# A change to a kernel

A Trainium2 kernel in Tile for eight cores. Each change is traced through the code before it is run; then its result is given, and at the end why.

## The inputs

From the reference program:

~~~python
D_MODEL = 1024
BATCH = 1
SEQ = 1024
DEPTH = 1
GLA_HEADS = 4
GLA_DK = 64
GLA_DV = 128
GLA_KEY = GLA_HEADS * GLA_DK
GLA_VAL = GLA_HEADS * GLA_DV
GLA_RANK = 16
GLA_TAU = 16.0
GLA_CHUNK = 64
SGU_HEADS = 4
SGU_CHUNK = 128
SGU_W = 512
SGU_DH = SGU_W // SGU_HEADS
CONV_GROUPS = 4
CONV_W = 512
CONV_K = 3
N_BRANCH = 3
D_FF = 2816
FFN_CONV_K = 3
EPS = 1e-6
IN_SPLITS = (GLA_KEY, GLA_KEY, GLA_VAL, GLA_VAL, GLA_RANK, SGU_W, SGU_W, CONV_W, CONV_W, CONV_W, N_BRANCH * D_MODEL)
IN_COLS = 2 * GLA_KEY + 2 * GLA_VAL + GLA_RANK + 2 * SGU_W + 3 * CONV_W + N_BRANCH * D_MODEL
kernel_name = 'hybrid_gla_sgu_shortconv_convffn'
_first_inputs = setup_float32
_narrow_inputs = setup_float32
~~~

The reference program's inputs, by name, type and shape, before any split over the cores:

~~~text
x: bfloat16 [1, 1024, 1024]
norm_mix: bfloat16 [1, 1024]
w_in: bfloat16 [1, 1024, 7184]
gla_w_alpha: bfloat16 [1, 16, 256]
gla_b_alpha: bfloat16 [1, 256]
gla_norm: bfloat16 [1, 512]
gla_w_out: bfloat16 [1, 512, 1024]
sgu_ln_g: bfloat16 [1, 512]
sgu_ln_b: bfloat16 [1, 512]
sgu_ws: bfloat16 [1, 4, 128, 128]
sgu_bs: bfloat16 [1, 4, 128]
sgu_w_out: bfloat16 [1, 512, 1024]
conv_w: bfloat16 [1, 3, 512]
conv_w_out: bfloat16 [1, 512, 1024]
w_o: bfloat16 [1, 1024, 1024]
norm_ffn: bfloat16 [1, 1024]
ffn_w_up: bfloat16 [1, 1024, 5632]
ffn_conv_w: bfloat16 [1, 3, 5632]
ffn_conv_b: bfloat16 [1, 5632]
ffn_w_down: bfloat16 [1, 2816, 1024]
norm_final: bfloat16 [1024]
~~~

## The kernel

This version passes the check below.

~~~python
import ml_dtypes
import numpy as np
import concourse.bass as bass
from concourse import mybir
BF = mybir.dt.bfloat16
F32 = mybir.dt.float32
AF = mybir.ActivationFunctionType
ALU = mybir.AluOpType
AX = mybir.AxisListType
GROUPS = [list(range(8))]
EPS = 1e-6
DFF = 2816
XS = set("xt junk junk2".split())
EARLY = set("""xh wgt2 wgt1 wgt0 wvs wqk wsu wcc wcx wcb wg hT v_t gv_t a_t gjunk aT q_b k_b
k_s q_s k_e q_m kT scm mx u_b cc_b pcv t1 t2 t3 th sg vn x_b0 x_b1 x_b2""".split())
MID = set("x_g0 x_g1 x_g2 sta cs sp eb enb osq sgr".split())
LATE = set("wdn ub x_a cw mg sq h2 xn fj fo".split())
FC = 352
FT = (128, 128, 96)
def input_shard_spec():
    h = ("core_b", "hbm")
    return {
        "gla_w_alpha": (None, None, h),
        "gla_b_alpha": (None, h),
        "gla_norm": (None, h),
        "sgu_ln_g": (None, h),
        "sgu_ln_b": (None, h),
        "sgu_ws": (None, h, None, None),
        "sgu_bs": (None, h, None),
        "conv_w": (None, None, h),
    }
def kernel(tc, ins, outs):
    nc = tc.nc
    V, S, P, T, G = nc.vector, nc.scalar, nc.gpsimd, nc.tensor, nc.sync
    x = ins["x"][0]
    w_in = ins["w_in"][0].rearrange("(k p) c -> p k c", p=128)
    out = outs[0][0]
    vpid = V.partition_id()
    vhf4 = V.snap((vpid // 4) * 4)
    vhd = V.snap(vpid % 4)
    with tc.sbuf_pool(name="sb", bufs=1) as sb, \
            tc.sbuf_pool(name="dy", bufs=1) as dy, \
            tc.psum_pool(name="pa", bufs=5) as pa, \
            tc.psum_pool(name="pb", bufs=3) as pb:
        offs = {}
        pos_x, pos_e, pos_m, pos_l = [0], [20480], [0], [0]
        def at(cnt, shape, dt, name):
            n = int(np.prod(shape[1:])) * (2 if dt == BF else 4)
            t = dy.tile(shape, dt, name=name, offset=cnt[0])
            offs[name] = cnt[0]
            cnt[0] += (n + 31) // 32 * 32
            return t
        def st(shape, dt, name):
            if name in XS:
                return at(pos_x, shape, dt, name)
            if name in EARLY:
                return at(pos_e, shape, dt, name)
            if name in MID:
                return at(pos_m, shape, dt, name)
            if name.rstrip("012345") in LATE:
                return at(pos_l, shape, dt, name)
            return sb.tile(shape, dt, name=name)
        def big(name):
            return pa.tile([128, 512], F32, name=name, tag="A")
        def sml(shape, dt, name):
            return pb.tile(shape, dt, name=name, tag="B")
        r_st = st([128, 8, 8], F32, "r_st")
        r_sm = st([64, 8, 128], BF, "r_sm")
        r_b = [st([128, 8, 64], BF, f"r_b{b}") for b in range(3)]
        r_g = [st([128, 8, 128], BF, f"r_g{b}") for b in range(3)]
        r_h = [[st([128, 8, 256], BF, f"r_h{h}{q}") for q in range(2)] for h in range(2)]
        r_a = [st([128, 8, 192], BF, f"r_a{h}") for h in range(2)]
        r_o = [st([128, 8, 512], BF, f"r_o{h}") for h in range(2)]
        shared = [r_st, r_sm, *r_b, *r_g, *r_h[0], *r_h[1], *r_a, *r_o]
        scr = st([128, 4], F32, "scr")
        V.memset(scr[:], 1.0)
        ones = st([128, 128], BF, "ones")
        V.memset(ones[:], 1.0)
        eye = np.eye(128, dtype=np.float32)
        up = np.triu(np.ones((128, 128), np.float32))
        blk = up.copy()
        blk[0:64, 64:128] = 0
        cst_d = nc.inline_tensor(np.concatenate([eye, up, blk], 1).astype(ml_dtypes.bfloat16), name="cst_d")
        cst = st([128, 384], BF, "cst")
        nmx = st([128, 8], BF, "nmx")
        with nc.allow_non_contiguous_dma(reason="one column of scales"):
            S.dma_start(out=nmx[:], in_=ins["norm_mix"][0].rearrange("(k p) -> p k", p=128))
        S.dma_start(out=cst[:], in_=cst_d[:, :])
        ident, upper, cmask = cst[:, 0:128], cst[:, 128:256], cst[:, 256:384]
        S.activation(scr[:, 1:2], scr[:, 0:1], AF.Sqrt)
        wout = [st([128, 4, 1024], BF, f"wo_{b}") for b in range(3)]
        def wout_load(b, q):
            nme = ("gla_w_out", "sgu_w_out", "conv_w_out")[b]
            src = ins[nme][0].rearrange("(k p) c -> p k c", p=128)
            load(out=wout[b][:, 2 * q:2 * q + 2, :], in_=src[:, 2 * q:2 * q + 2, :])
        depth, loads = 3, []
        def load(**kw):
            d = G.dma_start(**kw)
            if len(loads) >= depth:
                tc.add_manual_dep(d.ins, loads[-depth].ins.name, mybir.DependencyInfo(
                    mybir.DependencyClass.Sync, mybir.DependencyReason.DATA), reason="queue depth")
            loads.append(d)
            return d
        pid = G.partition_id()
        hf = G.snap(pid // 4)
        hd = G.snap(pid % 4)
        xt = st([128, 4, 1024], BF, "xt")
        for i in range(4):
            load(out=xt[:, i, :], in_=x[bass.ds(hf * 512 + 128 * i, 128), :])
        xh = st([2, 1024], BF, "xh")
        wgt = [st([128, 8, 256], BF, f"wgt{b}") for b in range(3)]
        def wgt_load(b):
            load(out=wgt[b][:], in_=w_in[:, :, bass.ds(hd * 256 + 4112 + 1024 * b, 256)])
        def wload(name, off):
            t = st([128, 8, 128], BF, name)
            load(out=t[:], in_=w_in[:, :, bass.ds(hd * 128 + off, 128)])
            return t
        wgt_load(2)
        wvs = st([128, 8, 272], BF, "wvs")
        wqk = st([128, 8, 128], BF, "wqk")
        load(out=wvs[:, :, 0:128], in_=w_in[:, :, bass.ds(hd * 128 + 512, 128)])
        load(out=wvs[:, :, 128:256], in_=w_in[:, :, bass.ds(hd * 128 + 2064, 128)])
        load(out=wvs[:, :, 256:272], in_=w_in[:, :, 1536:1552])
        load(out=wqk[:, :, 0:64], in_=w_in[:, :, bass.ds(hd * 64, 64)])
        load(out=wqk[:, :, 64:128], in_=w_in[:, :, bass.ds(hd * 64 + 256, 64)])
        wcc = wload("wcc", 3088)
        wcx = wload("wcx", 3600)
        wcb = wload("wcb", 2576)
        wsu = wload("wsu", 1552)
        wg = wload("wg", 1024)
        wgt_load(1)
        wgt_load(0)
        hfm_d = nc.inline_tensor(np.repeat(np.array([0, 0, 0, 0, 1, 1, 1, 1], np.float32)[:, None], 128, 1), name="hfm_d")
        hfm = st([128, 1], F32, "hfm")
        load(out=hfm[:], in_=hfm_d[bass.ds(pid, 1), :].rearrange("a p -> p a"))
        xo = st([128, 1024], BF, "xo")
        load(out=xo[0:64, :], in_=x[bass.ds(pid * 64, 64), :])
        load(out=xo[64:128, :], in_=x[bass.ds(pid * 64 + 512, 64), :])
        for b in (2, 1, 0):
            for q in range(2):
                wout_load(b, q)
        wo = st([128, 8, 1024], BF, "wo")
        src = ins["w_o"][0].rearrange("(k p) c -> p k c", p=128)
        for q in range(4):
            load(out=wo[:, 2 * q:2 * q + 2, :], in_=src[:, 2 * q:2 * q + 2, :])
        gF = st([128, 512], BF, "gF")
        for q in range(2):
            load(out=gF[64 * q:64 * q + 64, :], in_=ins["norm_final"][512 * q:512 * q + 512].partition_broadcast(64))
        wup = st([128, 8, 704], BF, "wup")
        src = ins["ffn_w_up"][0].rearrange("(k p) c -> p k c", p=128)
        for gv in range(2):
            load(out=wup[:, :, FC * gv:FC * gv + FC], in_=src[:, :, bass.ds(pid * FC + DFF * gv, FC)])
        rmask = st([64, 8, 64], BF, "rmask")
        V.memset(rmask[:], 1.0)
        V.memset(rmask[:, :, 0:1], 0.0)
        ones8 = st([64, 8], F32, "ones8")
        V.memset(ones8[:], 1.0)
        mhalf = st([128, 4], F32, "mhalf")
        V.memset(mhalf[:], -0.5)
        with tc.collective(replica_groups=GROUPS, shared_outs=[t[:] for t in shared], sems=16) as cc, \
                tc.manual_schedule(engines={mybir.EngineType.PE, mybir.EngineType.Activation, mybir.EngineType.SP,
                                            mybir.EngineType.Pool, mybir.EngineType.DVE}):
            sems = list(cc.sems)
            def xchg(dst, src_ap, **kw):
                sem = sems.pop(0)
                inc = cc.remote_dma_broadcast_einops(dst, src_ap, remote_sem=sem, **kw)
                cc.wait_inc(sem, inc, acquire=[dst])
            P.dma_start(out=xh[:], in_=x[510:512, :])
            kT = st([128, 4, 2, 64], BF, "kT")
            P.memset(kT[:], 0.0)
            wrm = sml([128, 512], F32, "wrm")
            for i in range(80):
                T.matmul(wrm[:, 0:128], ones[:], ones[:], start=(i == 0), stop=(i == 79))
            pm1 = st([32, 128], BF, "pm1")
            V.memset(pm1[:], 0.0)
            P.dma_start(out=pm1[8:9, :], in_=ins["gla_norm"][:, :])
            P.dma_start(out=pm1[9:10, 0:64], in_=ins["gla_b_alpha"][:, :])
            P.dma_start(out=pm1[10:13, :], in_=ins["conv_w"][0])
            wal = st([16, 64], BF, "wal")
            P.dma_start(out=wal[:], in_=ins["gla_w_alpha"][0])
            ws_t = st([128, 128], BF, "ws_t")
            P.dma_start(out=ws_t[:], in_=ins["sgu_ws"][0, 0])
            bs_t = st([1, 128], BF, "bs_t")
            P.dma_start(out=bs_t[:], in_=ins["sgu_bs"][0])
            P.dma_start(out=pm1[13:14, :], in_=ins["sgu_ln_g"][:, :])
            lnb = st([128, 128], BF, "lnb")
            P.dma_start(out=lnb[:], in_=ins["sgu_ln_b"][0].partition_broadcast(128))
            pm2 = st([32, 128], BF, "pm2")
            V.memset(pm2[:], 0.0)
            ppid = P.partition_id()
            P.dma_start(out=pm2[0:8, :], in_=ins["norm_ffn"][0].rearrange("(k p) -> k p", p=128))
            for gv in range(2):
                for j in range(3):
                    r0 = 8 + (gv * 3 + j) * 4
                    w = FT[j]
                    P.dma_start(out=pm2[r0:r0 + 3, 0:w],
                                in_=ins["ffn_conv_w"][0][:, bass.ds(ppid * FC + DFF * gv + 128 * j, w)])
                    P.dma_start(out=pm2[r0 + 3:r0 + 4, 0:w],
                                in_=ins["ffn_conv_b"][:, bass.ds(ppid * FC + DFF * gv + 128 * j, w)])
            pair = st([128, 128], F32, "pair")
            P.tensor_copy(pair[:], ident[:])
            P.tensor_copy(pair[0:64, 64:128], ident[0:64, 0:64])
            P.tensor_copy(pair[64:128, 0:64], ident[64:128, 64:128])
            ss = st([128, 4], F32, "ss")
            rs = st([128, 4], F32, "rs")
            junk = st([128, 1024], BF, "junk")
            junk2 = st([128, 1024], BF, "junk2")
            hT = st([128, 8, 512], BF, "hT")
            dg = [st([128, 128], BF, f"dg{i}") for i in range(4)]
            def stat(i):
                if i == 2:
                    V.scalar_tensor_tensor(junk2[:], xt[:, i, :], 1.0, xt[:, i, :], ALU.mult, ALU.mult,
                                           accum_out=ss[:, i:i + 1])
                else:
                    S.activation(junk[:], xt[:, i, :], AF.Square, accum_out=ss[:, i:i + 1])
            def root(i):
                S.activation(rs[:, i:i + 1], ss[:, i:i + 1], AF.Sqrt, bias=EPS, scale=1.0 / 1024)
                V.reciprocal(rs[:, i:i + 1], rs[:, i:i + 1])
                V.tensor_scalar(dg[i][:], ident[:], rs[:, i:i + 1], None, ALU.mult)
            def xnorm(i, eng):
                for q in range(2):
                    pt = big(f"pt{i}{q}")
                    for k in range(4):
                        T.matmul(pt[:, 128 * k:128 * k + 128], xt[:, i, 512 * q + 128 * k:512 * q + 128 * k + 128], dg[i][:],
                                 start=(k == 0), stop=(k == 3))
                    dst = hT[:, 4 * q:4 * q + 4, 128 * i:128 * i + 128]
                    if eng[q] == "V":
                        V.tensor_tensor(dst, pt[:].rearrange("p (a b) -> p a b", a=4),
                                        nmx[:, 4 * q:4 * q + 4].unsqueeze(2).to_broadcast([128, 4, 128]), ALU.mult)
                    else:
                        for k in range(4):
                            S.activation(dst[:, k, :], pt[:, 128 * k:128 * k + 128], AF.Copy, scale=nmf[:, 4 * q + k:4 * q + k + 1])
            nmf = st([128, 8], F32, "nmf")
            V.tensor_copy(nmf[:], nmx[:])
            stat(0)
            root(0)
            stat(1)
            root(1)
            stat(2)
            stat(3)
            root(3)
            xnorm(0, "SV")
            root(2)
            xnorm(1, "VV")
            xnorm(3, "SV")
            xnorm(2, "VS")
            hs = st([2, 1], F32, "hs")
            S.activation(junk[0:2, :], xh[:], AF.Square, accum_out=hs[:])
            S.activation(hs[:], hs[:], AF.Sqrt, bias=EPS, scale=1.0 / 1024)
            S.activation(scr[:, 2:3], scr[:, 0:1], AF.Gelu_apprx_tanh)
            V.reciprocal(hs[:], hs[:])
            dgh = st([2, 2], BF, "dgh")
            V.tensor_scalar(dgh[:], ident[0:2, 0:2], hs[:], None, ALU.mult)
            def proj(name, w, lo=0):
                p = big(name)
                for k in range(8):
                    T.matmul(p[:], w[:, k, lo:lo + 128], hT[:, k, :], start=(k == 0), stop=(k == 7))
                return p
            x_g = [None] * 3
            def gates(b, mid=None, mid2=None):
                x_g[b] = st([128, 8, 2, 64], BF, f"x_g{b}")
                for j in range(2):
                    p = proj(f"pg{b}{j}", wgt[b], 128 * j)
                    S.activation(x_g[b][:, :, j, :], p[:].rearrange("p (s t) -> p s t", s=8), AF.Tanh, scale=0.5)
                    if mid and j == 0:
                        mid()
                if mid2:
                    mid2()
                xchg(r_g[b][:], x_g[b][:].rearrange("p s j t -> p s (j t)"), rearrange="R p S f -> S p R f")
            gates(2)
            v_t = st([128, 4, 128], BF, "v_t")
            gv_t = st([128, 4, 128], BF, "gv_t")
            a_t = st([128, 4, 16], BF, "a_t")
            stt = st([128, 2, 4], F32, "stt")
            gjunk = st([128, 128], BF, "gjunk")
            for i in range(4):
                p = big(f"pv{i}")
                for k in range(8):
                    T.matmul(p[:, 0:272], hT[:, k, 128 * i:128 * i + 128], wvs[:, k, :], start=(k == 0), stop=(k == 7))
                V.tensor_copy(a_t[:, i, :], p[:, 256:272])
                V.tensor_copy(v_t[:, i, :], p[:, 0:128])
                S.activation(gv_t[:, i, :], p[:, 128:256], AF.Gelu_apprx_tanh, accum_out=stt[:, 0, i:i + 1])
                V.scalar_tensor_tensor(gjunk[:], gv_t[:, i, :], 1.0, gv_t[:, i, :], ALU.mult, ALU.mult,
                                       accum_out=stt[:, 1, i:i + 1])
            xchg(r_st[:], stt[:].rearrange("p a b -> p (a b)"), repeat="R p f -> S p R f")
            pa_t = sml([16, 512], BF, "pa_t")
            for i in range(4):
                T.transpose(pa_t[:, 128 * i:128 * i + 128], a_t[:, i, :], ident[:])
            aT = st([16, 512], BF, "aT")
            V.tensor_copy(aT[:], pa_t[:])
            pmp = sml([128, 32], BF, "pmp")
            T.transpose(pmp[:], pm1[:], ident[0:32, 0:32])
            prm = st([128, 32], F32, "prm")
            V.tensor_copy(prm[:], pmp[:])
            gnh = st([128, 1], F32, "gnh")
            V.tensor_scalar(gnh[:], prm[:, 8:9], 0.5, None, ALU.mult)
            nba = st([128, 1], F32, "nba")
            V.tensor_scalar(nba[:], prm[:, 9:10], -1.0, None, ALU.mult)
            ph = sml([128, 8, 2], F32, "ph")
            for k in range(8):
                T.matmul(ph[:, k, :], xh[:, 128 * k:128 * k + 128], dgh[:], start=(k == 0), stop=(k == 7))
            hTh = st([128, 8, 2], BF, "hTh")
            V.tensor_tensor(hTh[:], ph[:], nmx[:].unsqueeze(2).to_broadcast([128, 8, 2]), ALU.mult)
            pws = sml([128, 128], BF, "pws")
            T.transpose(pws[:], ws_t[:], ident[:])
            wsT = st([128, 128], BF, "wsT")
            V.tensor_tensor(wsT[:], pws[:], upper[:], ALU.mult)
            pr = sml([128, 128], F32, "pr")
            T.matmul(pr[:], lnb[:], wsT[:], start=True, stop=False)
            T.matmul(pr[:], ones[0:1, :], bs_t[:], start=False, stop=True)
            rmx = st([128, 128], F32, "rmx")
            V.tensor_copy(rmx[:], pr[:])
            pqk = proj("pqk", wqk)
            pz = sml([64, 512], F32, "pz")
            T.matmul(pz[:], wal[:], aT[:], start=True, stop=True)
            sp = st([64, 512], F32, "sp")
            S.activation(sp[:], pz[:], AF.Softplus, bias=nba[0:64, :], scale=-1.0)
            q_b = st([64, 512], BF, "q_b")
            k_b = st([64, 512], BF, "k_b")
            V.tensor_copy(k_b[:], pqk[64:128, :])
            S.activation(q_b[:], pqk[0:64, :], AF.Copy, scale=0.125)
            S.activation(scr[:, 3:4], scr[:, 0:1], AF.Exp)
            cs = st([64, 8, 64], F32, "cs")
            V.tensor_tensor_scan(cs[:].rearrange("p a b -> p (a b)"), rmask[:].rearrange("p a b -> p (a b)"),
                                 sp[:], 0.0, ALU.mult, ALU.add)
            pcu = st([64, 9], F32, "pcu")
            V.memset(pcu[:, 0:1], 0.0)
            V.tensor_tensor_scan(pcu[:, 1:9], ones8[:], cs[:, :, 63], 0.0, ALU.mult, ALU.add)
            eb = st([64, 512], BF, "eb")
            enb = st([64, 512], BF, "enb")
            csf = cs[:].rearrange("p a b -> p (a b)")
            S.activation(enb[:], csf, AF.Exp, scale=1.0 / 16)
            dec = st([64, 8], F32, "dec")
            S.activation(dec[:], cs[:, :, 63], AF.Exp, scale=-1.0 / 16)
            S.activation(eb[:], csf, AF.Exp, scale=-1.0 / 16)
            pex = st([64, 8], F32, "pex")
            S.activation(pex[:], pcu[:, 0:8], AF.Exp, scale=-1.0 / 16)
            phh = sml([128, 2, 2], F32, "phh")
            for q, w in enumerate((wcc, wcx)):
                for k in range(8):
                    T.matmul(phh[:, q, :], w[:, k, :], hTh[:, k, :], start=(q == 0 and k == 0), stop=(q == 1 and k == 7))
            lst = st([128, 8], F32, "lst")
            V.tensor_reduce(lst[:], r_st[:, bass.ds(vhf4, 4), :].rearrange("p r c -> p c r"), AX.X, ALU.add)
            lvr = st([128, 4], F32, "lvr")
            V.tensor_scalar(lst[:], lst[:], 1.0 / 512, None, ALU.mult)
            chh = st([128, 2], F32, "chh")
            V.tensor_scalar(chh[:], phh[:, 0, :], hfm[:, 0:1], None, ALU.mult)
            V.tensor_tensor(lvr[:], lst[:, 0:4], lst[:, 0:4], ALU.mult)
            pcv = st([128, 514], BF, "pcv")
            V.tensor_tensor(pcv[:, 0:2], phh[:, 1, :], chh[:], ALU.mult)
            V.tensor_tensor(lvr[:], lst[:, 4:8], lvr[:], ALU.subtract)
            V.tensor_scalar(lvr[:], lvr[:], 0.0, EPS, ALU.max, ALU.add)
            P.tensor_tensor(lvr[:], lvr[:], mhalf[:], ALU.pow)
            k_s = st([64, 8, 64], BF, "k_s")
            q_s = st([64, 8, 64], BF, "q_s")
            k_e = st([64, 8, 64], BF, "k_e")
            q_m = st([64, 8, 64], BF, "q_m")
            fl = lambda t: t[:].rearrange("p a b -> p (a b)")
            V.tensor_tensor(fl(k_s), k_b[:], enb[:], ALU.mult)
            V.tensor_tensor(k_e[:], k_s[:], dec[:].unsqueeze(2).to_broadcast([64, 8, 64]), ALU.mult)
            V.tensor_tensor(fl(q_s), q_b[:], eb[:], ALU.mult)
            dez = st([64, 8], F32, "dez")
            V.memset(dez[:, 0:1], 0.0)
            V.tensor_copy(dez[:, 1:8], dec[:, 1:8])
            lnm = st([128, 4], F32, "lnm")
            V.scalar_tensor_tensor(lnm[:], lst[:, 0:4], -1.0, lvr[:], ALU.mult, ALU.mult)
            dez_v = dy.tile([64, 64, 8], F32, name="dez_v", offset=offs["wvs"])
            P.tensor_copy(dez_v[:], dez[:].unsqueeze(1).to_broadcast([64, 64, 8]))
            P.tensor_tensor(q_m[:], q_s[:], pex[:].unsqueeze(2).to_broadcast([64, 8, 64]), ALU.mult)
            pcc = proj("pcc", wcc)
            cc_b = st([128, 512], BF, "cc_b")
            S.activation(cc_b[:], pcc[:], AF.Copy)
            pcx = proj("pcx", wcx)
            V.tensor_tensor(pcv[:, 2:514], pcx[:], cc_b[:], ALU.mult)
            t1 = st([128, 512], BF, "t1")
            t2 = st([128, 512], BF, "t2")
            t3 = st([128, 512], BF, "t3")
            S.activation(t1[:], pcv[:, 2:514], AF.Copy, scale=prm[:, 12:13])
            pke = sml([128, 4, 64], BF, "pke")
            for i in range(4):
                T.transpose(pke[:, i, :], k_e[:, 2 * i:2 * i + 2, :].rearrange("p a b -> p (a b)"), ident[0:64, 0:64])
            for p in range(2):
                V.tensor_copy(kT[64 * p:64 * p + 64, :, p, :], pke[64 * p:64 * p + 64, :, :])
            pcb = proj("pcb", wcb)
            pst = [sml([64, 64, 8], F32, f"pst{g}") for g in range(2)]
            sta = st([64, 128, 8], F32, "sta")
            for g in range(2):
                for n in range(8):
                    T.matmul(pst[g][:, :, n], kT[:, n // 2, n % 2, :], v_t[:, n // 2, 64 * g:64 * g + 64],
                             start=(n == 0), stop=(n == 7))
                V.tensor_tensor_scan(sta[:, 64 * g:64 * g + 64, :].rearrange("p v n -> p (v n)"),
                                     dez_v[:].rearrange("p v n -> p (v n)"),
                                     pst[g][:].rearrange("p v n -> p (v n)"), 0.0, ALU.mult, ALU.add)
            s_e = st([64, 128], BF, "s_e")
            V.tensor_copy(s_e[:], sta[:, :, 7])
            xchg(r_sm[:], s_e[:], repeat="R p f -> S p R f")
            vn = st([128, 4, 128], BF, "vn")
            for i in range(4):
                S.activation(vn[:, i, :], gv_t[:, i, :], AF.Identity, bias=lnm[:, i:i + 1], scale=lvr[:, i:i + 1])
            s_b = st([64, 7, 128], BF, "s_b")
            S.activation(s_b[:], sta[:, :, 0:7].rearrange("p v n -> p n v"), AF.Copy)
            psc = big("psc")
            for i in range(4):
                T.matmul(psc[:, 128 * i:128 * i + 128], k_s[:, 2 * i:2 * i + 2, :].rearrange("p a b -> p (a b)"),
                         q_s[:, 2 * i:2 * i + 2, :].rearrange("p a b -> p (a b)"), start=(i == 0), stop=(i == 3))
            V.scalar_tensor_tensor(t2[:], pcv[:, 1:513], prm[:, 11:12], t1[:], ALU.mult, ALU.add)
            V.scalar_tensor_tensor(t3[:], pcv[:, 0:512], prm[:, 10:11], t2[:], ALU.mult, ALU.add)
            x_b = [st([128, 512], BF, f"x_b{b}") for b in range(3)]
            V.tensor_tensor(x_b[2][:], pcb[:], t3[:], ALU.mult)
            def a2a(b):
                xchg(r_b[b][:], x_b[b][:].rearrange("p (s t) -> p s t", s=8), rearrange="R p S t -> S p R t")
            a2a(2)
            psu = proj("psu", wsu)
            u_b = st([128, 512], BF, "u_b")
            S.activation(u_b[:], psu[:], AF.Gelu_apprx_tanh)
            scm = st([128, 4, 128], BF, "scm")
            V.scalar_tensor_tensor(scm[:], psc[:].rearrange("p (a b) -> p a b", a=4), 3.0e38,
                                   cmask[:].unsqueeze(1).to_broadcast([128, 4, 128]), ALU.min, ALU.mult)
            pgo = proj("pgo", wg)
            th = st([128, 512], BF, "th")
            S.activation(th[:], pgo[:], AF.Tanh, scale=0.5)
            pmx = big("pmx")
            for i in range(4):
                T.matmul(pmx[:, 128 * i:128 * i + 128], vn[:, i, :], wsT[:], start=(i == 0), stop=(i == 3))
            mx = st([128, 4, 128], BF, "mx")
            V.scalar_tensor_tensor(mx[:], pmx[:].rearrange("p (a b) -> p a b", a=4), prm[:, 13:14],
                                   rmx[:].unsqueeze(1).to_broadcast([128, 4, 128]), ALU.mult, ALU.add)
            V.tensor_tensor(x_b[1][:], mx[:].rearrange("p a b -> p (a b)"), u_b[:], ALU.mult)
            a2a(1)
            sg = st([128, 512], BF, "sg")
            V.scalar_tensor_tensor(sg[:], th[:], 1.0, pgo[:], ALU.add, ALU.mult)
            gpo = []
            def gla_out():
                smb = st([64, 128], BF, "smb")
                V.tensor_scalar(smb[:].unsqueeze(1), r_sm[:, bass.ds(vhd, 1), :], hfm[0:64, 0:1], None, ALU.mult)
                po = big("po")
                for i in range(4):
                    T.matmul(po[:, 128 * i:128 * i + 128], v_t[:, i, :], scm[:, i, :], start=(i == 0), stop=False)
                for n in range(1, 8):
                    T.matmul(po[:, 64 * n:64 * n + 64], s_b[:, n - 1, :], q_s[:, n, :], start=False, stop=False)
                T.matmul(po[:], smb[:], fl(q_m), start=False, stop=True)
                osq = st([128, 512], BF, "osq")
                S.activation(osq[:], po[:], AF.Square)
                gpo.append(po)
                gpo.append(osq)
            gates(1, gla_out)
            po, osq = gpo
            pos = sml([128, 4], F32, "pos")
            for i in range(4):
                T.matmul(pos[:, i:i + 1], osq[:, 128 * i:128 * i + 128], ones[:, 0:1], start=(i == 0), stop=(i == 3))
            ov = st([128, 4], F32, "ov")
            V.tensor_scalar(ov[:], pos[:], 1.0 / 128, EPS, ALU.mult, ALU.add)
            P.tensor_tensor(ov[:], ov[:], mhalf[:], ALU.pow)
            odg = st([128, 4, 128], BF, "odg")
            for i in range(4):
                V.tensor_scalar(odg[:, i, :], ident[:], ov[:, i:i + 1], None, ALU.mult)
            pxo = sml([128, 8, 128], BF, "pxo")
            for k in range(8):
                T.transpose(pxo[:, k, :], xo[:, 128 * k:128 * k + 128], ident[:])
            xTo = st([128, 8, 128], BF, "xTo")
            S.activation(xTo[:], pxo[:], AF.Copy)
            def mid():
                por = sml([128, 512], F32, "por")
                for i in range(4):
                    T.matmul(por[:, 128 * i:128 * i + 128], ones[:], odg[:, i, :], start=(i == 0), stop=(i == 3))
                sgr = st([128, 512], BF, "sgr")
                V.tensor_tensor(sgr[:], sg[:], por[:], ALU.mult)
                V.scalar_tensor_tensor(x_b[0][:], po[:], gnh[:, 0:1], sgr[:], ALU.mult, ALU.mult)
                a2a(0)
            gates(0, mid)
            S.activation(scr[:, 1:2], scr[:, 0:1], AF.Sqrt)
            pmp2 = sml([128, 32], BF, "pmp2")
            T.transpose(pmp2[:], pm2[:], ident[0:32, 0:32])
            prf = st([128, 32], F32, "prf")
            V.tensor_copy(prf[:], pmp2[:])
            nfb = st([128, 8], BF, "nfb")
            V.tensor_copy(nfb[:], pmp2[:, 0:8])
            py = {}
            mg = {}
            x2, h2w = [], []
            def ymm(h, b):
                p = big(f"py{h}{b}")
                for m in range(8):
                    for d in range(4):
                        T.matmul(p[:, 64 * m:64 * m + 64], wout[b][:, d, 128 * m:128 * m + 128],
                                 r_b[b][:, 4 * h + d, :], start=(m == 0 and d == 0), stop=(m == 7 and d == 3))
                py[h, b] = p
            def gmul(h, b):
                t = st([128, 512], BF, f"mg{h}{b}")
                V.scalar_tensor_tensor(t[:], r_g[b][:, 4 * h:4 * h + 4, :].rearrange("p r f -> p (r f)"), 1.0, py[h, b][:],
                                       ALU.add, ALU.mult)
                mg[h, b] = t
            def madd(h, a, b):
                V.tensor_tensor(mg[h, b][:], mg[h, a][:], mg[h, b][:], ALU.add)
            def womm(h):
                pc = sml([128, 512], F32, f"pc{h}")
                for m in range(8):
                    for k in range(8):
                        T.matmul(pc[:, 64 * m:64 * m + 64], wo[:, k, 128 * m:128 * m + 128],
                                 mg[h, 0][:, 64 * k:64 * k + 64], start=(m == 0 and k == 0), stop=(m == 7 and k == 7))
                xx = st([128, 8, 64], BF, f"x2{h}")
                V.scalar_tensor_tensor(xx[:], pc[:].rearrange("p (a b) -> p a b", a=8), 0.5,
                                       xTo[:, :, 64 * h:64 * h + 64], ALU.mult, ALU.add)
                x2.append(xx)
                sq = st([128, 8, 64], BF, f"sq{h}")
                S.activation(sq[:], xx[:], AF.Square)
                xnn = st([128, 8, 64], BF, f"xn{h}")
                P.tensor_tensor(xnn[:], xx[:], nfb[:].unsqueeze(2).to_broadcast([128, 8, 64]), ALU.mult)
                return sq, xnn
            def normx(h, sq, xnn):
                pn = sml([128, 64], F32, f"pn{h}")
                for k in range(8):
                    T.matmul(pn[:], ones[:], sq[:, k, :], start=(k == 0), stop=(k == 7))
                sd = st([128, 64], F32, f"sd{h}")
                S.activation(sd[:], pn[:], AF.Sqrt, bias=EPS, scale=1.0 / 1024)
                V.reciprocal(sd[:], sd[:])
                t = st([128, 8, 64], BF, f"h2{h}")
                for q in range(2):
                    w = V.tensor_tensor(t[:, 4 * q:4 * q + 4, :], xnn[:, 4 * q:4 * q + 4, :],
                                        sd[:].unsqueeze(1).to_broadcast([128, 4, 64]), ALU.mult)
                    xchg(r_h[h][q][:], t[:, 4 * q:4 * q + 4, :].rearrange("p a b -> p (a b)"), repeat="R p f -> S p R f")
                h2w.append(w)
            ymm(0, 2)
            gmul(0, 2)
            ymm(0, 1)
            gmul(0, 1)
            madd(0, 2, 1)
            ymm(0, 0)
            gmul(0, 0)
            madd(0, 1, 0)
            ymm(1, 2)
            gmul(1, 2)
            a0 = womm(0)
            ymm(1, 1)
            gmul(1, 1)
            madd(1, 2, 1)
            ymm(1, 0)
            gmul(1, 0)
            madd(1, 1, 0)
            normx(0, *a0)
            a1 = womm(1)
            wdn = []
            def second():
                normx(1, *a1)
                S.activation(scr[:, 2:3], scr[:, 0:1], AF.Silu)
                wdn.extend([st([128, 8, 1024], BF, f"wdn{j}") for j in range(3)])
                src = ins["ffn_w_down"][0].rearrange("(r q) n -> q r n", q=FC)
                for q in range(4):
                    for j in range(3):
                        d = load(out=wdn[j][0:FT[j], 2 * q:2 * q + 2, :],
                                    in_=src[128 * j:128 * j + FT[j], 2 * q:2 * q + 2, :])
                        tc.add_manual_dep(d.ins, h2w[1].ins.name, mybir.DependencyInfo(
                            mybir.DependencyClass.Sync, mybir.DependencyReason.DATA), reason="behind the exchange")
            ub = [st([128, 2 + 1024], BF, f"ub{t}") for t in range(6)]
            for t in range(6):
                V.memset(ub[t][:, 0:2], 0.0)
            x_a = [st([128, 3, 512], BF, f"x_a{h}") for h in range(2)]
            V.memset(x_a[0][96:128, 2, :], 0.0)
            V.memset(x_a[1][96:128, 2, :], 0.0)
            cw = [st([128, 512], BF, f"cw{t}") for t in range(6)]
            for h in range(2):
                rh = [r_h[h][q][:].rearrange("p r (k t) -> p k r t", k=4) for q in range(2)]
                for j in range(3):
                    n = FT[j]
                    res = []
                    for gv in range(2):
                        t = gv * 3 + j
                        r0 = 8 + t * 4
                        p = big(f"pu{h}{t}")
                        for k in range(8):
                            T.matmul(p[0:n, :].rearrange("p (r t) -> p r t", r=8), wup[:, k, FC * gv + 128 * j:FC * gv + 128 * j + n],
                                     rh[k // 4][:, k % 4], start=(k == 0), stop=(k == 7))
                        if h == 0 and t == 0:
                            second()
                        S.activation(ub[t][0:n, 2 + 512 * h:514 + 512 * h], p[0:n, :], AF.Copy)
                        c = cw[t]
                        S.activation(c[0:n, :], p[0:n, :], AF.Identity, bias=prf[0:n, r0 + 3:r0 + 4],
                                     scale=prf[0:n, r0 + 2:r0 + 3])
                        V.scalar_tensor_tensor(c[0:n, :], ub[t][0:n, 1 + 512 * h:513 + 512 * h], prf[0:n, r0 + 1:r0 + 2],
                                               c[0:n, :], ALU.mult, ALU.add)
                        V.scalar_tensor_tensor(c[0:n, :], ub[t][0:n, 512 * h:512 + 512 * h], prf[0:n, r0:r0 + 1],
                                               c[0:n, :], ALU.mult, ALU.add)
                        res.append(c)
                    S.activation(res[0][0:n, :], res[0][0:n, :], AF.Silu)
                    V.tensor_tensor(x_a[h][0:n, j, :], res[0][0:n, :], res[1][0:n, :], ALU.mult)
                if h:
                    S.activation(scr[:, 1:2], scr[:, 0:1], AF.Sqrt)
                xchg(r_a[h][:].rearrange("p r (j t) -> p r j t", j=3),
                     x_a[h][:].rearrange("p j (s t) -> p j s t", s=8), rearrange="R p j S t -> S p R j t")
            for h in range(2):
                pe = big(f"pe{h}")
                for k in range(4):
                    for q in range(2):
                        T.matmul(pe[64 * q:64 * q + 64, 128 * k:128 * k + 128], x2[h][:, 4 * q + k, :], ident[:],
                                 start=(k == 0), stop=False)
                for r in range(8):
                    for j in range(3):
                        n = FT[j]
                        for q in range(2):
                            T.matmul(pe[64 * q:64 * q + 64, :], r_a[h][0:n, r, 64 * j:64 * j + 64],
                                     wdn[j][0:n, r, 512 * q:512 * q + 512], start=False, stop=(r == 7 and j == 2))
                fs = st([128, 1], F32, f"fs{h}")
                fo = st([128, 512], BF, f"fo{h}")
                S.activation(fo[:], pe[:], AF.Square, accum_out=fs[:])
                pf = sml([128, 1], F32, f"pf{h}")
                T.matmul(pf[:], pair[:], fs[:], start=True, stop=True)
                fr = st([128, 1], F32, f"fr{h}")
                S.activation(fr[:], pf[:], AF.Sqrt, bias=EPS, scale=1.0 / 1024)
                V.reciprocal(fr[:], fr[:])
                V.scalar_tensor_tensor(fo[:], pe[:], fr[:, 0:1], gF[:], ALU.mult, ALU.mult)
                xchg(r_o[h][:], fo[:], repeat="R p f -> S p R f")
                for q in range(2):
                    G.dma_start(out=out[512 * h:512 * h + 512, 512 * q:512 * q + 512].rearrange("(r t) f -> t r f", t=64),
                                in_=r_o[h][64 * q:64 * q + 64, :, :])
~~~

## The check

Each version is built for the chip and then run in the instruction-level simulator with its race detector on. The run must end, and the outputs must be finite and agree with the reference within bounds. A version can fail by a data race, a semaphore race, a deadlock, NaN or inf, wrong values, a read of memory that it has not written, or a refusal by the build. The simulator fills memory that was never written with NaN and refuses most reads of bytes that still belong to an earlier tile. Tile gives a tile its slot at its first write; tiles of one tag take their slots in the order in which the code first writes them, while other ready work may be reordered; a deadlock over slots is found when the kernel is built.

## Change 1, to the kernel above

~~~diff
--- before.py
+++ after.py
@@ -2,6 +2,7 @@
 import numpy as np
 import concourse.bass as bass
 from concourse import mybir
+from concourse.replica_groups import PhysicalAddress, get_dma_mask_from_physical, logical_to_physical_core_id
 BF = mybir.dt.bfloat16
 F32 = mybir.dt.float32
 AF = mybir.ActivationFunctionType
@@ -10,7 +11,7 @@
 GROUPS = [list(range(8))]
 EPS = 1e-6
 DFF = 2816
-XS = set("xt junk junk2".split())
+XS = set("xt junk".split())
 EARLY = set("""xh wgt2 wgt1 wgt0 wvs wqk wsu wcc wcx wcb wg hT v_t gv_t a_t gjunk aT q_b k_b
 k_s q_s k_e q_m kT scm mx u_b cc_b pcv t1 t2 t3 th sg vn x_b0 x_b1 x_b2""".split())
 MID = set("x_g0 x_g1 x_g2 sta cs sp eb enb osq sgr".split())
@@ -204,21 +205,16 @@
             ss = st([128, 4], F32, "ss")
             rs = st([128, 4], F32, "rs")
             junk = st([128, 1024], BF, "junk")
-            junk2 = st([128, 1024], BF, "junk2")
             hT = st([128, 8, 512], BF, "hT")
             dg = [st([128, 128], BF, f"dg{i}") for i in range(4)]
             def stat(i):
-                if i == 2:
-                    V.scalar_tensor_tensor(junk2[:], xt[:, i, :], 1.0, xt[:, i, :], ALU.mult, ALU.mult,
-                                           accum_out=ss[:, i:i + 1])
-                else:
-                    S.activation(junk[:], xt[:, i, :], AF.Square, accum_out=ss[:, i:i + 1])
+                S.activation(junk[:], xt[:, i, :], AF.Square, accum_out=ss[:, i:i + 1])
             def root(i):
                 S.activation(rs[:, i:i + 1], ss[:, i:i + 1], AF.Sqrt, bias=EPS, scale=1.0 / 1024)
                 V.reciprocal(rs[:, i:i + 1], rs[:, i:i + 1])
                 V.tensor_scalar(dg[i][:], ident[:], rs[:, i:i + 1], None, ALU.mult)
             def xnorm(i, eng):
-                for q in range(2):
+                for q in (1, 0):
                     pt = big(f"pt{i}{q}")
                     for k in range(4):
                         T.matmul(pt[:, 128 * k:128 * k + 128], xt[:, i, 512 * q + 128 * k:512 * q + 128 * k + 128], dg[i][:],
@@ -228,22 +224,19 @@
                         V.tensor_tensor(dst, pt[:].rearrange("p (a b) -> p a b", a=4),
                                         nmx[:, 4 * q:4 * q + 4].unsqueeze(2).to_broadcast([128, 4, 128]), ALU.mult)
                     else:
-                        for k in range(4):
-                            S.activation(dst[:, k, :], pt[:, 128 * k:128 * k + 128], AF.Copy, scale=nmf[:, 4 * q + k:4 * q + k + 1])
+                        acts.append((dst, pt, q))
+            acts = []
+            def late():
+                for dst, pt, q in acts:
+                    for k in range(4):
+                        S.activation(dst[:, k, :], pt[:, 128 * k:128 * k + 128], AF.Copy, scale=nmf[:, 4 * q + k:4 * q + k + 1])
             nmf = st([128, 8], F32, "nmf")
             V.tensor_copy(nmf[:], nmx[:])
-            stat(0)
-            root(0)
-            stat(1)
-            root(1)
-            stat(2)
-            stat(3)
-            root(3)
-            xnorm(0, "SV")
-            root(2)
-            xnorm(1, "VV")
-            xnorm(3, "SV")
-            xnorm(2, "VS")
+            for i in range(4):
+                stat(i)
+                root(i)
+                xnorm(i, "VV" if i < 2 else "SV")
+            late()
             hs = st([2, 1], F32, "hs")
             S.activation(junk[0:2, :], xh[:], AF.Square, accum_out=hs[:])
             S.activation(hs[:], hs[:], AF.Sqrt, bias=EPS, scale=1.0 / 1024)
@@ -251,8 +244,14 @@
             V.reciprocal(hs[:], hs[:])
             dgh = st([2, 2], BF, "dgh")
             V.tensor_scalar(dgh[:], ident[0:2, 0:2], hs[:], None, ALU.mult)
-            def proj(name, w, lo=0):
+            def proj(name, w, lo=0, split=False):
                 p = big(name)
+                if split:
+                    for t in range(2):
+                        for k in range(8):
+                            T.matmul(p[:, 256 * t:256 * t + 256], w[:, k, lo:lo + 128], hT[:, k, 256 * t:256 * t + 256],
+                                     start=(t == 0 and k == 0), stop=(t == 1 and k == 7))
+                    return p
                 for k in range(8):
                     T.matmul(p[:], w[:, k, lo:lo + 128], hT[:, k, :], start=(k == 0), stop=(k == 7))
                 return p
@@ -260,7 +259,7 @@
             def gates(b, mid=None, mid2=None):
                 x_g[b] = st([128, 8, 2, 64], BF, f"x_g{b}")
                 for j in range(2):
-                    p = proj(f"pg{b}{j}", wgt[b], 128 * j)
+                    p = proj(f"pg{b}{j}", wgt[b], 128 * j, split=(b == 2 and j == 0))
                     S.activation(x_g[b][:, :, j, :], p[:].rearrange("p (s t) -> p s t", s=8), AF.Tanh, scale=0.5)
                     if mid and j == 0:
                         mid()
@@ -533,11 +532,11 @@
             a0 = womm(0)
             ymm(1, 1)
             gmul(1, 1)
+            normx(0, *a0)
+            ymm(1, 0)
             madd(1, 2, 1)
-            ymm(1, 0)
             gmul(1, 0)
             madd(1, 1, 0)
-            normx(0, *a0)
             a1 = womm(1)
             wdn = []
             def second():
@@ -587,18 +586,35 @@
                     S.activation(scr[:, 1:2], scr[:, 0:1], AF.Sqrt)
                 xchg(r_a[h][:].rearrange("p r (j t) -> p r j t", j=3),
                      x_a[h][:].rearrange("p j (s t) -> p j s t", s=8), rearrange="R p j S t -> S p R j t")
-            for h in range(2):
-                pe = big(f"pe{h}")
-                for k in range(4):
-                    for q in range(2):
-                        T.matmul(pe[64 * q:64 * q + 64, 128 * k:128 * k + 128], x2[h][:, 4 * q + k, :], ident[:],
-                                 start=(k == 0), stop=False)
-                for r in range(8):
+            pes = []
+            def down(h, r0, r1):
+                if r0 == 0:
+                    pe = big(f"pe{h}")
+                    pes.append(pe)
+                    for k in range(4):
+                        for q in range(2):
+                            T.matmul(pe[64 * q:64 * q + 64, 128 * k:128 * k + 128], x2[h][:, 4 * q + k, :], ident[:],
+                                     start=(k == 0), stop=False)
+                pe = pes[h]
+                for r in range(r0, r1):
                     for j in range(3):
                         n = FT[j]
                         for q in range(2):
                             T.matmul(pe[64 * q:64 * q + 64, :], r_a[h][0:n, r, 64 * j:64 * j + 64],
                                      wdn[j][0:n, r, 512 * q:512 * q + 512], start=False, stop=(r == 7 and j == 2))
+            def gather(h, fo):
+                sem = sems.pop(0)
+                for arm in tc.SwitchCoreId([mybir.EngineType.Pool], n=256):
+                    node, rank = arm.node_id_4, arm.logical % 8
+                    phys = [logical_to_physical_core_id(arm.logical - rank + r, node, trn_type="TRN2") for r in range(8)]
+                    to = PhysicalAddress.from_phys(phys[0])
+                    cc.remote_dma(r_o[h][:, rank, :], fo[:], remote_sem=sem, pid=to.pnc, routing_id=to.rid,
+                                  dma_engine_mask=get_dma_mask_from_physical(phys[rank], phys[0]))
+                    if rank == 0:
+                        inc = sum(get_dma_mask_from_physical(p, phys[0]).bit_count() for p in phys)
+                        cc.wait_inc(sem, inc, acquire=[r_o[h][:]])
+            def final(h):
+                pe = pes[h]
                 fs = st([128, 1], F32, f"fs{h}")
                 fo = st([128, 512], BF, f"fo{h}")
                 S.activation(fo[:], pe[:], AF.Square, accum_out=fs[:])
@@ -608,7 +624,12 @@
                 S.activation(fr[:], pf[:], AF.Sqrt, bias=EPS, scale=1.0 / 1024)
                 V.reciprocal(fr[:], fr[:])
                 V.scalar_tensor_tensor(fo[:], pe[:], fr[:, 0:1], gF[:], ALU.mult, ALU.mult)
-                xchg(r_o[h][:], fo[:], repeat="R p f -> S p R f")
+                gather(h, fo)
                 for q in range(2):
                     G.dma_start(out=out[512 * h:512 * h + 512, 512 * q:512 * q + 512].rearrange("(r t) f -> t r f", t=64),
                                 in_=r_o[h][64 * q:64 * q + 64, :, :])
+            down(0, 0, 8)
+            down(1, 0, 3)
+            final(0)
+            down(1, 3, 8)
+            final(1)
~~~

### Trace

1. The hunks, in order.
- New import of `PhysicalAddress`, `get_dma_mask_from_physical` and `logical_to_physical_core_id`.
- `junk2` leaves `XS`. `stat` uses ScalarE for all four `i`, writing `junk` and `ss`.
- `xnorm` runs q = 1 then 0. Its ScalarE evacuations go into `acts` and are issued by `late()`. This touches tag "A" (5 slots) and `hT`.
- `proj` gains `split`, used for `pg20` only. It touches one PSUM bank.
- `normx(0, *a0)` moves before `ymm(1, 0)`, and `madd(1, 2, 1)` moves after it. Tags A and B.
- The tail becomes `down`, `gather` and `final`. `pe0` and `pe1` are open together, and `r_o` is now filled by `cc.remote_dma` toward rank 0 only.

2. Placement in `dy`. `xt` takes 4·1024·2 = 8192 bytes, so it covers 0–8192, and `junk` covers 8192–10240. No tile of `XS` now sits at 10240–12288.
MID starts at 0: `x_g2` 0–2048, `sp` to 4096, `cs` to 6144, `eb` to 7168, `enb` to 8192, `sta` to 12288, `x_g1` to 14336, `osq` to 15360, `x_g0` to 17408, `sgr` to 18432.
EARLY stays at the fixed 20480, so no offset moves except that one tile disappears. The last user of `junk` is the `hs` Square, traced before `sta`. `x_g2` overlies `xt`, whose last readers are the `xnorm` matmuls, traced before `gates(2)`. The layout is sound.

3. Names in `xnorm`. `acts.append` is a closure reference. `acts = []` runs before the first call, and `nmf` is written before `late()` reads it. For i = 0, 1 the string is "VV". For i = 2, 3 it is "SV": q = 1 takes V and q = 0 is deferred. Each `dst` is a distinct `hT` block, so 16 blocks of four `k` chunks are all written: six pairs (i, q) by VectorE and two by ScalarE.

4. Does deferral starve tag A? First writes come in the order pt01, pt00, pt11, pt10, pt21, pt20, pt31, pt30. The first five fill the slots. pt20 needs pt01 freed, pt31 needs pt00 and pt30 needs pt11, all by VectorE copies issued before them. Only pt20 and pt30 wait for `late()`, which depends on nothing later. pg20 can take pt10's slot. There is no cycle.

5. ScalarE order: Square(0), Sqrt(0), Square(1), Sqrt(1), and so on. VectorE: reciprocal(i), dg(i), then copies of pt(i). The VectorE copy of pt(i) waits for PE, which waits for dg(i), already issued on VectorE. The next ScalarE stat waits for none of these. Each `ss` column has one writer and is read by its own root. Repeated writes to `junk` come from one engine and nothing reads it.

6. Split projection: is the second half accumulated onto stale PSUM?
At t=0, k=0, `start=True` clears the bits of the whole 2 KiB bank on all four quadrants, as the Trainium skill's PSUM page states. Columns 0:256 then accumulate for k = 1..7.
At t=1, k=0 there is no start and columns 256:512 have clear bits, so they are overwritten. k = 1..7 add, and stop falls at t=1, k=7. Operands are [128,128] and [128,256], one bank of output. The values equal the unsplit form. Columns 256:512 of `hT` include the `late()` blocks, issued earlier on ScalarE.

7. Middle reorder. `womm(0)` writes `sq0` and `xn0` and returns them. `normx(0)` reads those, writes `pn0` (B), `sd0` and `h20`, and pops two semaphores. `ymm(1,0)` follows, then `madd(1,2,1)` reads mg12 and mg11, both written. `gmul(1,0)` reads py10, `madd(1,1,0)` follows, and `womm(1)` reads mg10 through `mg[1, 0]` complete.
LATE allocations keep the order mg12, sq0, xn0, mg11, mg10, sq1, xn1, because `h20` and `sd0` do not land in LATE: "h20" strips to "h". Pool still sees xn0, two exchanges, then xn1. Pop order is unchanged.

8. Tail PSUM. `down(0,0,8)` opens pe0: for each q, `start=(k == 0)` clears partitions 64q..64q+63, two separate quadrants, and k = 1..3 land on cleared columns. Then 8·3 matmuls per q accumulate, with stop at r=7, j=2.
`down(1,0,3)` opens pe1 in another slot of A and runs r = 0, 1, 2. `final(0)` has PE write pf0 under tag B, a third bank, so pe1's bits survive. `down(1,3,8)` skips the seeding since r0=3, takes `pes[1]` and runs r = 3..7. ScalarE and VectorE read pe0 while PE writes pe1, in different banks. Sums and flags are complete.

9. Does PE now wait in a circle? pf0 sits behind `down(1,0,3)`, which needs `r_a[1]` from all cores. That exchange is issued after `x_a[1]` and before any `down`, and needs no output of `final(0)`. `wdn` needs only h2w[1]. No cycle.

10. Semaphore budget. Pops: g2, st, sm, b2, b1, g1, b0, g0 = 8; r_h four = 12; r_a two = 14; `gather` two = 16, matching `sems=16`.

11. `gather`, by hand. For rank 3, `phys` lists ranks 0..7 of its group, `to` is phys[0], and the destination is `r_o[h][:, 3, :]`, [128,512] from `fo`. Rank 0 sends to itself at slot 0. The eight slots are disjoint and fill all of rank 0's `r_o`.
The sender's mask is mask(phys[rank], phys[0]), and the wait is the sum of the same function's bit counts over p. Contributors and the waited total agree. Waiting for the full sum means no partial count can satisfy it, even with eight senders sharing one semaphore. h=0 and h=1 use different semaphores and tiles.

12. Hang in the wait? Rank 0's Pool waits for eight h=0 sends. Peers send h=0 without waiting for rank 0's h=0 wait, then proceed to h=1. Rank 0's own h=0 send precedes its wait. The final `G.dma_start` follows the acquire traced on `r_o[h][:]`. How the switch carries that acquire past its arms is not in the printed lines.

13. What do ranks 1..7 store? `if rank == 0` guards the wait, and nobody writes their `r_o`, yet they still run `G.dma_start(out=..., in_=r_o[h][...])`. Their own `out` therefore receives unfilled bytes, NaN in the simulator. Nothing computes on them; they are only copied. The printed lines do not say whether the outputs of ranks 1..7 are compared. `shared_outs` declares `r_o` as externally filled, so the build sees a producer. If every rank's output were checked, NaN would appear at once. If rank 0's is the result, they are harmless.

14. Weighing. Steps 2 to 12 leave no ordering, bank, slot or count fault. The riskiest new access is the store from `r_o` on ranks other than 0. For rank 0 it is closed by `cc.wait_inc(sem, inc, acquire=[r_o[h][:]])`; for the others it is closed only if their copies are not the result. The code narrows both transfer and wait to rank 0 consistently, which fits a result taken from rank 0. The forecast is a pass, with NaN in the other ranks' outputs as the main alternative.

Verdict before the run: it passes the check (chance of passing: 64 in 100).

### Result

The version read memory that it had not written, or went out of bounds.

~~~text
concourse.bass_interp.WorkerFailure: Worker process crashed during simulation: 2 (exit code 1), 3 (exit code 1), 4 (exit code 1), 5 (exit code 1), 6 (exit code 1), 7 (exit code 1), 8 (exit code 1)
Worker 2 raised RuntimeError: Attempt to read data for sbuf tensor r_o0_122 (id: 20) accessed memory that's uninitialized
(The other workers' errors are in this exception's `raised`, and on stderr.)
~~~

## Trying a fix

Step 13 found it. Sends and `cc.wait_inc` cover rank 0 only, yet every core stores from `r_o[h]`; `r_o0_122` is likely `r_o0`, and workers 2 to 8 are likely ranks 1 to 7. The patch runs both stores only where the buffer is filled, after its wait.

~~~diff
--- before.py
+++ after.py
@@ -614,4 +614,7 @@
                         inc = sum(get_dma_mask_from_physical(p, phys[0]).bit_count() for p in phys)
                         cc.wait_inc(sem, inc, acquire=[r_o[h][:]])
+                        for q in range(2):
+                            P.dma_start(out=out[512 * h:512 * h + 512, 512 * q:512 * q + 512].rearrange("(r t) f -> t r f", t=64),
+                                        in_=r_o[h][64 * q:64 * q + 64, :, :])
             def final(h):
                 pe = pes[h]
@@ -626,7 +629,4 @@
                 V.scalar_tensor_tensor(fo[:], pe[:], fr[:, 0:1], gF[:], ALU.mult, ALU.mult)
                 gather(h, fo)
-                for q in range(2):
-                    G.dma_start(out=out[512 * h:512 * h + 512, 512 * q:512 * q + 512].rearrange("(r t) f -> t r f", t=64),
-                                in_=r_o[h][64 * q:64 * q + 64, :, :])
             down(0, 0, 8)
             down(1, 0, 3)
~~~

Only the rank 0 arm now reads `r_o[h]`, and its stores wait for that arm's announced count. Pool issues them, the engine the switch already carries. Rank 0's Pool waits before its h=1 send, but no peer's h=0 send needs that send, so no circle forms. The main risk is that the check compares the outputs of ranks 1 to 7, which stay unwritten; a store inside a switch arm is a smaller one. Chance of passing: 62 in 100.

The patched version passed the check.

The run confirms that no other core needs to store and that the acquire orders the store within the arm. The patch cures the fault and keeps the narrowed gather, though the patched version was not run on a chip. With the stores moved from `G` to `P`, rank 0's Pool now waits for the h=0 count before its h=1 send. No other printed place reads `r_o`.

## Why change 1 failed

By the stated check, reading memory that the version has not written fails by itself, whether or not the result is compared. Before the change, `xchg(r_o[h][:], fo[:], repeat="R p f -> S p R f")` filled the source of the store on every core. On a chip the failing version would likely store leftover SBUF bytes into the ignored outputs while rank 0's stays right (not run).

The trace in hindsight. Step 13 reached the place and let it go. It wrote that "nobody writes their `r_o`, yet they still run `G.dma_start`", then set it aside with "Nothing computes on them; they are only copied", asked only whether the outputs of ranks 1 to 7 are compared, and concluded that if rank 0's is the result, "they are harmless". Its claim that their `out` receives "NaN in the simulator" is false too: the run stopped at the refused read. It assumed that a DMA copy of unwritten bytes is harmless unless its result is judged. The check lists "a read of memory that it has not written" as a failure of its own, and the store's source operand is such a read. The unguarded `for q in range(2):` after `gather(h, fo)` showed it. Step 14 repeated the error and named NaN as the alternative, not the refused read.

Step 12's "Rank 0's Pool waits for eight h=0 sends" is false for the failing version: the declaration itself holds no engine; later accesses of the acquired buffer wait for the count. Only in the patched version, where Pool itself issues the stores, does Pool wait there. Step 3's "16 blocks" should be eight, matching its own six plus two pairs. Step 9's "`wdn` needs only h2w[1]" leaves out two kinds of wait: the "queue depth" dependencies that `load` adds, and the last uses of the earlier tiles on the bytes that `wdn` takes in `dy`. None of these needs an output of `final(0)`, so its finding of no cycle stands.

To carry over. When a broadcast to all cores becomes a send to one core, list every read of the landing buffer that the other cores still execute, final stores included, and find who writes those bytes on each of them. Whether the result is compared does not excuse the read under this check.
